# A change to a kernel

A Trainium2 kernel in Tile. Each change is traced through the code before it is run; then its result is given, and at the end why.

## The inputs

From the reference program:

~~~python
D_MODEL = 1024
BATCH = 1
SEQ = 256
DEPTH = 1
MIX_WIDTH = D_MODEL
MLA_WIDTH = MIX_WIDTH // 2
RET_WIDTH = MIX_WIDTH - MLA_WIDTH
MLA_HEADS = 4
MLA_NOPE_DIM = 128
MLA_ROPE_DIM = 64
MLA_QK_DIM = MLA_NOPE_DIM + MLA_ROPE_DIM
MLA_V_DIM = MLA_WIDTH // MLA_HEADS
MLA_Q_RANK = 256
MLA_KV_RANK = 128
Q_BLOCK = 128
RET_HEADS = 4
RET_HEAD_DIM = RET_WIDTH // RET_HEADS
RET_CHUNK = 128
MEM_TOKENS = 256
CROSS_HEADS = 4
CROSS_HEAD_DIM = D_MODEL // CROSS_HEADS
N_GROUPS = 4
EXPERTS_PER_GROUP = 8
N_EXPERTS = N_GROUPS * EXPERTS_PER_GROUP
TOP_K = 2
EXPERT_FF = 256
ROPE_BASE = 10000.0
EPS = 1e-6
NEG_INF = -1e30
IN_SPLITS = (MLA_Q_RANK, MLA_KV_RANK, MLA_ROPE_DIM, RET_WIDTH, RET_WIDTH, RET_WIDTH, RET_WIDTH)
IN_COLS = sum(IN_SPLITS)
DEPTH_2 = 2
HEAD_DIM = 64
FOX_HEADS = 8
FOX_WIDTH = FOX_HEADS * HEAD_DIM
POOL_GROUPS = 4
POOL_WINDOWS = (2, 4, 8, 16)
POOL_WIDTH = D_MODEL - FOX_WIDTH
POOL_GROUP_DIM = POOL_WIDTH // POOL_GROUPS
RWKV_HEADS = D_MODEL // HEAD_DIM
def setup_inputs(seed=0):
    out = dict(first_inputs(seed))
    for name, value in second_inputs(seed + 1).items():
        if name != "x":
            out[name + "_2"] = value
    return out
def setup_inputs(seed=0):
    import zlib
    import numpy as np
    out = dict(_drawn_inputs(seed))
    spreads = {}
    factors = {'mla_q_norm_g': 7.082,
     'mla_kv_norm_g': 8.0,
     'mla_q_qk_g': 8.0,
     'mla_k_qk_g': 8.0,
     'ret_gn_g': 13.815,
     'cross_norm_g': 8.0,
     'mem_norm_g': 4.01,
     'cross_q_qk_g': 4.271,
     'cross_k_qk_g': 4.673,
     'hy_f_bias_2': 21.808,
     'hy_q_gain_2': 118.944,
     'hy_k_gain_2': 123.4,
     'rw_k_k_2': 200.0,
     'rw_ln_b_2': 200.0,
     'moe_norm_g': 8.0,
     'router_b_group': 8.0,
     'router_b_expert': 8.0,
     'ffn_norm_2': 3.246,
     'hy_pool_scale_2': 33.063,
     'rw_w0_2': 3.654,
     'rw_w1_2': 8.0,
     'rw_w2_2': 8.0,
     'rw_a0_2': 2.776,
     'rw_a1_2': 3.354,
     'rw_a2_2': 3.321,
     'rw_k_a_2': 20.662,
     'rw_r_k_2': 2.979,
     'rw_ln_w_2': 44.842}
    for name, (base, spread) in spreads.items():
        noise = np.random.default_rng([zlib.crc32(name.encode()), seed]).standard_normal(out[name].shape)
        drawn = base * np.exp(spread * noise) if base else spread * noise
        out[name] = __import__('jax').numpy.asarray(drawn.astype(out[name].dtype))
    for name, factor in factors.items():
        out[name] = (out[name] * factor).astype(out[name].dtype)
    return out
~~~

## The kernel

This version passes the check below. Parts that the changes do not touch are left out, as marked.

~~~python
import math
from contextlib import ExitStack
import numpy as np
import concourse.bass as bass
import concourse.tile as tile
from concourse import mybir
F32 = mybir.dt.float32
F32R = mybir.dt.float32r
I32 = mybir.dt.int32
AF = mybir.ActivationFunctionType
ALU = mybir.AluOpType
AX = mybir.AxisListType
PSUM = bass.MemoryType.PSUM
P = 128
D = 1024
T = 256
# ... lines 17 to 19 left out
CW = 1024
def make_consts():
# ... lines 22 to 30 left out
    for h in range(4):
        lg = math.log1p(-(2.0 ** (-5 - h)))
        ret.append(np.where(t >= j, np.exp((t - j) * lg) * (128 ** -0.5), 0.0))
    c["ret"] = np.concatenate(ret, axis=1).astype(f32)
    c["ones"] = np.ones((P, P), dtype=f32)
    c["strict"] = (i[:, None] < i[None, :]).astype(f32)
    c["iota"] = np.tile(np.concatenate([np.arange(32), 4 - np.arange(4), 8 - np.arange(8)])[None, :], (P, 1)).astype(f32)
    c["incl"] = np.concatenate([(i[:, None] <= i[None, :]), np.ones((P, P))], axis=1).astype(f32)
    c["sel8"] = np.repeat(np.eye(8), P, axis=1).astype(f32)
    pool = []
    tt = np.arange(T)
    for w in (2, 4, 8, 16):
        m = ((tt[None, :] >= tt[:, None]) & (tt[None, :] < tt[:, None] + w)) / np.minimum(tt[None, :] + 1.0, w) - np.eye(T)
# ... lines 44 to 67 stand in the diff
        self.h = []
        for k in range(0, nk, 4):
            n = min(4, nk - k)
            self.h.append(
                [
                    b.pp.tile([P, n * T], F32R, tag=f"{tag}{s}", bufs=bufs, name=b.nm(tag)).rearrange("p (k c) -> p k c", k=n)
# ... lines 74 to 76 left out
    def k(self, k, lo=0, hi=T):
        return [self.h[k // 4][s][:, k % 4, lo:hi] for s in range(2)]
    def blk(self, k, n, lo=0, hi=T):
# ... lines 80 to 82 left out
        self.f, self.k0 = f, k0
    def k(self, k, lo=0, hi=T):
        return self.f.k(self.k0 + k, lo, hi)
class Block:
    def __init__(self, ctx, tc, I, C, out, dbg=None, phases="ABCDEFG"):
        self.ctx, self.tc, self.nc, self.I, self.C, self.out = ctx, tc, tc.nc, I, C, out
        self.dbg = dbg or {}
        e = ctx.enter_context
        self.cp = e(tc.tile_pool(name="cp", bufs=1))
        self.wp = e(tc.tile_pool(name="wp", bufs=1))
        self.ap = e(tc.tile_pool(name="ap", bufs=1))
        self.small = e(tc.tile_pool(name="small", bufs=1))
# ... lines 95 to 101 stand in the diff
            with tc.tile_pool(name="pM", bufs=1) as self.pm:
                if "A" in phases:
                    with tc.tile_pool(name="pA", bufs=1) as self.pp:
                        x = self.phase_a(x, "B" in phases)
                    self.dump("xA", x)
                if "B" in phases:
                    with tc.tile_pool(name="pB", bufs=1) as self.pp:
# ... lines 109 to 112 left out
        if "C" in phases:
            with tc.tile_pool(name="pC", bufs=1) as self.pp:
                x = self.phase_c(x)
            self.dump("xC", x)
        for l, (a, b) in enumerate(("DE", "FG")):
            if a in phases:
                with tc.tile_pool(name="p" + a, bufs=1) as self.pp:
                    x = (self.phase_d, self.phase_f)[l](x)
                self.dump("x" + a, x)
            if b in phases:
                with tc.tile_pool(name="p" + b, bufs=1) as self.pp:
# ... lines 124 to 130 left out
    def nm(self, s="t"):
        self.n += 1
        return f"{s}_{self.n}"
    def t(self, shape, tag, bufs=1, dt=F32):
        pool = self.small if shape[-1] * (shape[1] if len(shape) > 2 else 1) <= 32 else self.pp
        return pool.tile(list(shape), dt, tag=tag, bufs=bufs, name=self.nm(tag))
    def s2(self, n, p=P):
        return self.pp.tile([P, 512], F32, tag="s2", bufs=self.n2, name=self.nm("s2"))[:p, :n]
    def s4(self, n, p=P):
        return self.pp.tile([P, 1024], F32, tag="s4", bufs=self.n4, name=self.nm("s4"))[:p, :n]
    def psa(self, w=512):
        return self.pa.tile([P, 512], F32, tag="acc", name=self.nm("acc"))[:, :w]
    def psb(self, w=512, p=P):
        return self.pb.tile([P, 512], F32, tag="ps", name=self.nm("ps"))[:p, :w]
# ... lines 145 to 147 left out
    def dump_tm(self, name, ap, dst=None):
        if name in self.dbg:
            self.nc.sync.dma_start(self.dbg[name].rearrange("(t p) n -> p t n", p=P), ap)
    def mm(self, out, lhsT, rhs, start, stop):
        self.nc.tensor.matmul(out, lhsT, rhs, start=start, stop=stop, skip_group_check=True)
    def mm3(self, out, a, b, start, stop):
        self.mm(out, a[0], b[0], start, False)
        self.mm(out, a[0], b[1], False, False)
        self.mm(out, a[1], b[0], False, stop)
    def tr(self, out, in_):
        k = in_.shape[0]
        self.nc.tensor.transpose(out, in_, self.ident[:k, :k])
    def act(self, out, in_, func=AF.Copy, **kw):
        self.nc.scalar.activation(out, in_, func, **kw)
    def tt(self, out, a, b, op):
        self.nc.vector.tensor_tensor(out, a, b, op)
    def stt(self, out, a, s, b, op0=ALU.mult, op1=ALU.mult):
        self.nc.vector.scalar_tensor_tensor(out, a, s, b, op0, op1)
    def ts(self, out, a, s1, s2=None, op0=ALU.mult, op1=None):
        if op1 is None:
            self.nc.vector.tensor_scalar(out, a, s1, None, op0)
        else:
            self.nc.vector.tensor_scalar(out, a, s1, s2, op0, op1)
    def rstd(self, ssq, scale, eps, bufs=2):
# ... lines 172 to 177 left out
    def split(self, src, tag="f", bufs=2):
        shape = list(src.shape)
# ... lines 180 to 187 left out
    def split_to(self, a, b, src):
        self.nc.scalar.copy(a, src)
        self.tt(b, src, a.bitcast(F32), ALU.subtract)
    def vec_b(self, ap, n, tag="vb", bufs=1):
        v = self.pp.tile([P, n], F32, tag=tag, bufs=bufs, name=self.nm(tag))
        self.nc.gpsimd.dma_start(v, ap.partition_broadcast(P))
        return v
    def wchunk(self, w, k0, nk, c0, ncol):
        r = self.wp.tile([P, CW], F32, tag="w", bufs=NRAW, name=self.nm("w"))
        r = r[:, : nk * ncol].rearrange("p (k c) -> p k c", k=nk)
        self.nc.sync.dma_start(r, w[k0 * P : (k0 + nk) * P, c0 : c0 + ncol].rearrange("(k p) c -> p k c", p=P))
# ... lines 199 to 210 stand in the diff
        for k0 in range(0, nk, step):
            kk = min(step, nk - k0)
            w12 = self.wsplit(self.wchunk(w, k0, kk, c0, ncol))
            for k in range(kk):
                for t in range(2):
# ... lines 216 to 222 stand in the diff
        for t in range(2):
            evac(t, ps[t])
    def consts(self):
        nc = self.nc
        self.k = {}
        for name in ("ident", "causal", "invf"):
            a = self.C[name]
            tl = self.cp.tile(list(a.shape), F32, name="c_" + name)
            nc.scalar.dma_start(tl, a)
            self.k[name] = tl
        self.ident = self.k["ident"]
        self.mhalf = self.cp.tile([P, 16], F32, name="mhalf")
# ... lines 235 to 239 left out
    def to_fm(self, src, nk, f, t, k0=0):
        for b in range(0, nk, 4):
            m = min(4, nk - b)
            ps = self.psb(m * P)
            for j in range(m):
                self.tr(ps[:, j * P : (j + 1) * P], src[:, (b + j) * P : (b + j + 1) * P])
            pv = ps.rearrange("p (k c) -> p k c", k=m)
            self.split_to(*f.blk(k0 + b, m, t * P, (t + 1) * P), pv)
    def new_f(self, nk=8, tag="f", bufs=None):
# ... lines 249 to 261 left out
    def ssq_heads(self, src, H, W):
        sq = (self.s2 if H * W <= 512 else self.s4)(H * W).rearrange("p (h w) -> p h w", h=H)
        self.act(sq, src, AF.Square)
        ss = self.t([P, 16], "ssh", 4)[:, :H]
        self.nc.vector.tensor_reduce(ss, sq, AX.X, ALU.add)
        return ss
# ... lines 268 to 278 left out
        kk = self.t([P, 2, n], "angk", 1)
        self.ts(kk, ang, 1.0 / (2 * math.pi))
        magic = 12582912.0
        self.ts(kk, kk, magic, op0=ALU.add)
        self.ts(kk, kk, magic, op0=ALU.subtract)
# ... lines 284 to 293 left out
        self.act(cos, ang, AF.Sin, scale=0.5)
# ... lines 295 to 309 left out
    def softmax(self, ps, n, H, scale, diag=None):
# ... lines 311 to 321 left out
        nm = self.t([P, 8], "nmx", 4)[:, :H]
# ... lines 323 to 333 left out
        nc, I = self.nc, self.I
# ... lines 335 to 358 left out
        kT = self.t([P, 4, T], "rkT", 1)
        def rope_fm(dst):
            def go(t, ps):
                r = self.s2(512).rearrange("p (h n) -> p h n", h=4)
                self.rope(r, ps.rearrange("p (h w) -> p h w", h=4), t, 64, 4, 32)
                pt = self.psb(512)
                for h in range(4):
                    self.tr(pt[:, h * P : (h + 1) * P], r[:, h, :])
                self.act(dst[:, :, t * P : (t + 1) * P], pt.rearrange("p (h c) -> p h c", h=4))
            return go
        self.lin_tm(f, W, 448, 512, 8, rope_fm(qT))
        mix = self.mla(cb, fc, gqq, gkk)
# ... lines 371 to 382 left out
            def go(t, ps):
                self.tt(y[:, t, c * 512 : (c + 1) * 512], ps, x[:, t, c * 512 : (c + 1) * 512], ALU.add)
# ... lines 385 to 389 left out
        nc, I = self.nc, self.I
        mix = self.new_f()
# ... lines 392 to 453 left out
        scale = 192.0 ** -0.5
# ... lines 455 to 492 left out
        ps = self.psb(512)
# ... lines 494 to 509 left out
        def go(t, ps):
            pv = ps.rearrange("p (h w) -> p h w", h=2)
            r = self.rstd(self.ssq_heads(pv, 2, 256), 1.0 / 256, EPS)
            n = self.s2(512)
            for h in range(2):
                self.stt(n[:, h * 256 : (h + 1) * 256], pv[:, h, :], r[:, h : h + 1], gain)
            pt = self.psb(512)
            for j in range(4):
                self.tr(pt[:, j * P : (j + 1) * P], n[:, j * P : (j + 1) * P])
            self.act(dst[:, 4 * c : 4 * c + 4, t * P : (t + 1) * P], pt.rearrange("p (h c) -> p h c", h=4))
        return go
    def memory(self):
        nc, I = self.nc, self.I
# ... lines 523 to 535 left out
        nc, I = self.nc, self.I
# ... lines 537 to 543 left out
        for h0 in (0, 2):
# ... lines 545 to 566 left out
        nc, I = self.nc, self.I
        NB = 9
        ones, strict, iota = (self.pp.tile([P, n], F32, name="c_" + k) for k, n in (("ones", P), ("strict", P), ("iota", 44)))
# ... lines 570 to 596 left out
        lg = self.pp.tile([P, 2, 36], F32, name="lg")
# ... lines 598 to 613 left out
        A, G = self.route(lg, bb, iota)
# ... lines 615 to 725 left out
    def route(self, lg, bb, iota):
# ... lines 727 to 751 left out
        gs = first_max(gbi, 4, 32, "gm")
# ... lines 753 to 756 left out
        sel = []
# ... lines 758 to 782 left out
        A, G = tl("A", 2, 32), tl("G", 2, 32)
        for src, dst in ((o1, A), (w, G)):
# ... lines 785 to 792 left out
    def lin_fm(self, f, w, c0, ncol, nk, evac):
        for j in range(0, ncol, 256):
            ps = self.psb(512)
            for k0 in range(0, nk, 4):
                kk = min(4, nk - k0)
                w12 = self.wsplit(self.wchunk(w, k0, kk, c0 + j, 256))
                self.fm_acc(ps, w12, f, k0, kk, nk)
            evac(j // 256, ps)
    def fm_acc(self, ps, w12, f, k0, kk, nk):
        for k in range(kk):
# ... lines 803 to 809 stand in the diff
                )
    def phase_d(self, x):
        nc, I = self.nc, self.I
        I = {k[:-2]: v for k, v in I.items() if k.endswith("_2")}
        gq = self.vec_b(I["hy_q_gain"][0], 64, "gq", 1)
        gk = self.vec_b(I["hy_k_gain"][0], 64, "gk", 1)
        fb = self.vec_b(I["hy_f_bias"][0], 8, "fb", 1)
        sel = self.t([8, 8 * P], "sel8", 1)
        nc.gpsimd.dma_start(sel, self.C["sel8"])
# ... lines 819 to 828 left out
        W = I["hy_w_in"][0]
        qT = self.t([P, 4, T], "qT", 1)
        kT = self.t([P, 4, T], "kT", 1)
        def head_evac(dst, g):
            def go(t, ps):
                pv = ps.rearrange("p (h w) -> p h w", h=8)
# ... lines 835 to 839 left out
                pt = self.psb(512)
# ... lines 841 to 854 left out
        pc = self.psb(T, 8)
# ... lines 856 to 861 left out
        sg = self.t([P, 4, T], "sg", 1)
# ... lines 863 to 892 left out
        for h0 in range(0, 8, 4):
            po = self.psb(512)
# ... lines 895 to 903 left out
        for g in range(0, 4, 2):
            pp = self.psb(512)
            for j in range(2):
                us = [u[:, k, (g + j) * P : (g + j + 1) * P] for k in range(2)]
                self.mm(pp[:, j * T : (j + 1) * T], us[0], band[:, g + j, :T], True, False)
                self.mm(pp[:, j * T + P : (j + 1) * T], us[1], band[:, g + j, T:], False, True)
            pl = self.s2(512)
            self.act(pl, pp)
            pm = self.psb(512)
            for j in range(2):
                self.mm(pm[:, j * T : (j + 1) * T], pw[:, g + j, :], pl[:, j * T : (j + 1) * T], True, True)
            for j in range(2):
                src = pm[:, j * T : (j + 1) * T]
                s = psc[:, g + j : g + j + 1]
                o1, o2 = o.k(4 + g + j)
                self.act(o1, src, AF.Copy, scale=s)
                self.stt(o2, src, s, o1.bitcast(F32), ALU.mult, ALU.subtract)
        return self.lin_res(o, I["hy_w_out"][0], x)
# ... lines 922 to 935 stand in the diff
        self.tr(pm, mr)
        mu = self.t([P, 48], "mu", 1)
# ... lines 938 to 944 stand in the diff
            xn = self.s4(D)
            ss = self.t([P, 1], "ss", 4)
            self.act(xn, x[:, t, :], AF.Square, accum_out=ss)
            r = self.rstd(ss, 1.0 / D, EPS)
            self.stt(xn, x[:, t, :], r, gb)
            for b in range(0, 8, 4):
                ps = self.psb(512)
                for j in range(4):
                    self.tr(ps[:, j * P : (j + 1) * P], xn[:, (b + j) * P : (b + j + 1) * P])
                self.act(hF[:, b : b + 4, 1 + t * P : 1 + (t + 1) * P], ps.rearrange("p (k c) -> p k c", k=4))
        def mix(i):
            f = self.new_f()
            for b in (0, 4):
                xm = self.s4(D).rearrange("p (k c) -> p k c", k=4)
                for k in range(4):
                    c = i * 8 + b + k
                    self.act(xm[:, k, :], hF[:, b + k, 1:], AF.Copy, scale=mu1[:, c : c + 1])
                    self.stt(xm[:, k, :], hF[:, b + k, :T], mu[:, c : c + 1], xm[:, k, :], ALU.mult, ALU.add)
                self.split_to(*f.blk(b, 4), xm)
            return f
        def rows(ap, n, extra=None):
            r = self.wp.tile([P, CW], F32, tag="w", bufs=NRAW, name=self.nm("w"))
            nc.sync.dma_start(r[:n], ap)
            m = n
# ... lines 969 to 1214 stand in the diff
        wg, wu, wd = (I[f"ffn_w_{n}_2"][l] for n in ("gate", "up", "down"))
        f = self.norm_fm([x[:, 0, :], x[:, 1, :]], I["ffn_norm_2"][l])
        F = wg.shape[1]
        acc = [self.psa(512) for _ in range(4)]
        n = F // 256
        for c in range(n):
            pg, pu = self.psb(512), self.psb(512)
            for ps, w in ((pg, wg), (pu, wu)):
# ... lines 1223 to 1225 left out
            self.act(h, pg, AF.Silu)
            self.tt(h, h, pu, ALU.mult)
            hv = h.rearrange("p (b c) -> p b c", b=2)
            h12 = self.split(hv, "h", 2)
            for b in range(2):
                w12 = self.wsplit(self.wchunk(wd, 2 * c + b, 1, 0, D))
                for t in range(2):
                    for m in range(2):
# ... lines 1234 to 1240 stand in the diff
        for t in range(2):
            for m in range(2):
                sl = slice(m * 512, (m + 1) * 512)
                self.tt(x[:, t, sl], acc[2 * t + m], x[:, t, sl], ALU.add)
        return x
    def group_norm(self, ps, H, W, eps):
# ... lines 1247 to 1255 left out
        for h in range(H):
            sl = slice(h * W, (h + 1) * W)
# ... lines 1258 to 1265 left out
def kernel(**inputs):
# ... lines 1267 to 1269 left out
    arrays, I, C = {}, {}, {}
# ... lines 1271 to 1273 left out
        I[name] = nc.dram_tensor(f"in_{name}_dram", a.shape, mybir.dt.from_np(a.dtype), kind="ExternalInput").ap()
    for name, a in make_consts().items():
        arrays[f"c_{name}_dram"] = a
        C[name] = nc.dram_tensor(f"c_{name}_dram", a.shape, mybir.dt.from_np(a.dtype), kind="ExternalInput").ap()
# ... lines 1278 to 1283 left out
~~~

## The check

Each version is built for the chip and then run in the instruction-level simulator with its race detector on. The run must end, and the outputs must be finite and agree with the reference within bounds. A version can fail by a data race, a semaphore race, a deadlock, NaN or inf, wrong values, a read of memory that it has not written, or a refusal by the build. The simulator fills memory that was never written with NaN and refuses most reads of bytes that still belong to an earlier tile. Tile gives a tile its slot at its first write; tiles of one tag take their slots in the order in which the code first writes them, while other ready work may be reordered; a deadlock over slots is found when the kernel is built.

## Change 1, to the kernel above

~~~diff
--- before.py
+++ after.py
@@ -44,24 +44,24 @@
         pool += [m[:P], m[P:, P:]]
     c["pool"] = np.concatenate(pool, axis=1).astype(f32)
     es = math.exp(-0.5)
-    ch = i // 64
-    same = ch[:, None] == ch[None, :]
-    c["cum"] = (-es * (same & (i[:, None] <= i[None, :])) + es * (same & (i[:, None] % 64 <= 31))).astype(f32)
-    d0, d1 = np.zeros((P, 3)), np.zeros((P, 3))
-    for n in range(3):
-        g0, g1 = n * 64, n * 64 + 64
-        for tok in range(T):
-            if (g0 + 32 <= tok < g0 + 64) or (g1 <= tok < g1 + 32):
-                (d0 if tok < P else d1)[tok % P, n] = -es
-    c["dsum"] = np.concatenate([d0, d1], axis=1).astype(f32)
+    j65 = np.arange(65)
+    cum = np.zeros((P, 2, 65))
+    for q in range(2):
+        u = i - 64 * q
+        inside = ((u >= 0) & (u < 64))[:, None]
+        cum[:, q, :] = inside * (es * (u[:, None] <= 31) - es * (u[:, None] < j65[None, :]))
+    c["cum"] = cum.reshape(P, 130).astype(f32)
     s64, t64 = (i % 64)[:, None], np.arange(64)[None, :]
-    up, upi = (s64 < t64), (s64 <= t64)
-    c["gmask"] = np.concatenate([up, upi], axis=1).astype(f32)
-    c["lmask"] = (s64 > t64).astype(f32)
-    lv = [(s64 // (2 * m) == t64 // (2 * m)) & (s64 // m % 2 == 0) & (t64 // m % 2 == 1) for m in (1, 2, 4, 8, 16, 32)]
-    lv.append((s64 // 2 == t64 // 2) & (s64 % 2 == 1) & (t64 % 2 == 0))
-    c["levels"] = np.concatenate(lv, axis=1).astype(f32)
-    c["eye64"] = np.tile(np.eye(64), (2, 1)).astype(f32)
+    low = (i < 64)[:, None]
+    c["gmask"] = np.concatenate(
+        [(low if q == 0 else ~low) & (s64 < t64) if half == 0 else (s64 <= t64) for q in range(2) for half in range(2)], axis=1
+    ).astype(f32)
+    sel = np.zeros((P, 8, 16))
+    for n in range(8):
+        sel[:64, n, 2 * n] = 1
+        sel[64:, n, 2 * n + 1] = 1
+    c["sel"] = sel.reshape(P, P).astype(f32)
+    c["selT"] = np.concatenate([sel[:, n, :].T for n in range(8)], axis=1).astype(f32)
     return {k: np.ascontiguousarray(v) for k, v in c.items()}
 class Feat:
     def __init__(self, b, nk, tag, bufs):
@@ -95,7 +95,7 @@
         self.pa = e(tc.tile_pool(name="pa", bufs=4, space=PSUM))
         self.pb = e(tc.tile_pool(name="pb", bufs=4, space=PSUM))
         self.n = 0
-        self.n2, self.n4, self.nf, self.nw = 8, 4, 4, 3
+        self.n2, self.n4, self.nf, self.nw, self.sw = 8, 4, 4, 3, 1024
         self.consts()
         x = self.load_x()
         if "A" in phases or "B" in phases:
@@ -199,12 +199,18 @@
         return r
     def wsplit(self, r):
         nk, ncol = r.shape[1], r.shape[2]
-        a = self.pp.tile([P, CW], F32R, tag="w1", bufs=self.nw, name=self.nm("w1"))
-        b = self.pp.tile([P, CW], F32R, tag="w2", bufs=self.nw, name=self.nm("w2"))
-        a = a[:, : nk * ncol].rearrange("p (k c) -> p k c", k=nk)
-        b = b[:, : nk * ncol].rearrange("p (k c) -> p k c", k=nk)
-        self.split_to(a, b, r)
-        return a, b
+        step = max(1, self.sw // ncol)
+        out = []
+        for k0 in range(0, nk, step):
+            n = min(step, nk - k0)
+            w = max(self.sw, ncol)
+            ab = [
+                self.pp.tile([P, w], F32R, tag=f"w{s}", bufs=self.nw, name=self.nm("ws"))[:, : n * ncol].rearrange("p (k c) -> p k c", k=n)
+                for s in (1, 2)
+            ]
+            self.split_to(*ab, r[:, k0 : k0 + n, :])
+            out += [[ab[0][:, j, :], ab[1][:, j, :]] for j in range(n)]
+        return out
     def lin_tm(self, f, w, c0, ncol, nk, evac):
         ps = [self.psa(ncol) for _ in range(2)]
         step = min(nk, CW // ncol)
@@ -216,7 +222,7 @@
                     self.mm3(
                         ps[t],
                         f.k(k0 + k, t * P, (t + 1) * P),
-                        [w12[s][:, k, :] for s in range(2)],
+                        w12[k],
                         k0 + k == 0,
                         k0 + k == nk - 1,
                     )
@@ -803,7 +809,7 @@
             for b in range(2):
                 self.mm3(
                     ps[:, b * T : (b + 1) * T],
-                    [w12[s][:, k, b * P : (b + 1) * P] for s in range(2)],
+                    [w[:, b * P : (b + 1) * P] for w in w12[k]],
                     f.k(k0 + k),
                     k0 + k == 0 and b == 0,
                     k0 + k == nk - 1,
@@ -922,14 +928,16 @@
     def phase_f(self, x):
         nc = self.nc
         I = {k[3:-2]: v[0] for k, v in self.I.items() if k.startswith("rw_")}
-        self.n2, self.n4, self.nf, self.nw = 5, 3, 3, 2
+        self.n2, self.n4, self.nf, self.nw, self.sw = 5, 2, 3, 3, 512
         c_ = {}
-        for n in ("cum", "dsum", "gmask", "lmask", "levels", "eye64"):
+        for n in ("cum", "gmask", "sel"):
             c_[n] = self.pp.tile(list(self.C[n].shape), F32, name="c_" + n)
             nc.gpsimd.dma_start(c_[n], self.C[n])
-        k8 = lambda: self.pp.tile([P, 2048], F32, tag="k8", bufs=11, name=self.nm("k8"))
+        k8 = lambda w=2048: self.pp.tile([P, 2080], F32, tag="k8", bufs=8, name=self.nm("k8"))[:, :w]
         tm = lambda: k8().rearrange("p (t d) -> p t d", t=2)
-        fmt = lambda: k8().rearrange("p (t h c) -> p t h c", t=2, h=16)
+        k4 = lambda n: self.pp.tile([P, D], F32, tag="k4", bufs=11, name=self.nm(n))
+        k32 = lambda n: k4(n).rearrange("p (a b) -> p a b", a=32)
+        fmt = lambda: k8().rearrange("p (i c t) -> p i c t", i=8, c=4)
         mr = self.s2(P, 48)
         nc.gpsimd.dma_start(mr, I["mu"].rearrange("i (k p) -> (i k) p", p=P))
         pm = self.psb(48)
@@ -938,7 +946,18 @@
         mu1 = self.t([P, 48], "mu1", 1)
         nc.vector.tensor_copy(mu, pm)
         self.ts(mu1, mu, -1.0, 1.0, ALU.mult, ALU.add)
-        hF = self.pp.tile([P, 8 * 257], F32, name="hF").rearrange("p (k c) -> p k c", k=8)
+        def columns(names):
+            r = self.s2(P, 8 * len(names))
+            for n, name in enumerate(names):
+                v = I[name] if len(I[name].shape) == 1 else I[name].rearrange("h c -> (h c)")
+                nc.gpsimd.dma_start(r[8 * n : 8 * n + 8], v.rearrange("(k p) -> k p", p=P))
+            pc = self.psb(8 * len(names))
+            self.tr(pc, r)
+            o = self.pp.tile([P, 8 * len(names)], F32, name="cols")
+            nc.vector.tensor_copy(o, pc)
+            return [o[:, 8 * n : 8 * n + 8] for n in range(len(names))]
+        a0c, kkc, kac, rkc = columns(("a0", "k_k", "k_a", "r_k"))
+        hF = k8(8 * 257).rearrange("p (k c) -> p k c", k=8)
         nc.vector.memset(hF[:, :, 0:1], 0.0)
         gb = self.vec_b(self.I["mix_norm_2"][1], D, "s4", self.n4)
         for t in range(2):
@@ -969,246 +988,279 @@
             if extra is not None:
                 nc.sync.dma_start(r[n : n + 1], extra.unsqueeze(0))
                 m = n + 1
-            a = self.pp.tile([P, CW], F32R, tag="w1", bufs=self.nw, name=self.nm("w1"))[:m]
-            b = self.pp.tile([P, CW], F32R, tag="w2", bufs=self.nw, name=self.nm("w2"))[:m]
-            self.split_to(a, b, r[:m])
-            return a, b
-        def small_split(n):
-            return [self.pp.tile([P, T], F32R, tag=f"lo{s}", bufs=2, name=self.nm("lo"))[:n] for s in range(2)]
-        def lora(f, w1, w2, bias, func, out, ofunc):
+            cut = self.wsplit(r.rearrange("p (k c) -> p k c", k=2))
+            return [[q[:m] for q in ab] for ab in cut]
+        def small_split(n, tag="lo", bufs=1):
+            return [self.pp.tile([P, T], F32R, tag=f"{tag}{s}", bufs=2 if tag == "lg" else 1, name=self.nm(tag))[:n] for s in range(2)]
+        def low_rank(f, w1, func, n):
             ps = self.psb(T, 64)
             w12 = self.wsplit(self.wchunk(w1, 0, 8, 0, 64))
             for k in range(8):
-                self.mm3(ps, [w12[s][:, k, :] for s in range(2)], f.k(k), k == 0, k == 7)
-            u = self.s2(T, 65)
-            nc.vector.memset(u[64:65], 1.0)
+                self.mm3(ps, w12[k], f.k(k), k == 0, k == 7)
+            u = self.s2(T, n)
+            if n > 64:
+                nc.vector.memset(u[64:n], 1.0)
             self.act(u[:64], ps, func)
-            us = small_split(65)
+            us = small_split(n)
             self.split_to(us[0], us[1], u)
-            w2s = rows(w2, 64, bias)
-            for t in range(2):
-                for c in range(2):
-                    po = self.psb(512)
-                    sl = slice(c * 512, (c + 1) * 512)
-                    self.mm3(po, [q[:, t * P : (t + 1) * P] for q in us], [q[:, sl] for q in w2s], True, True)
-                    self.act(out[:, t, sl], po, ofunc)
+            return us
+        us = low_rank(mix(1), I["w1"], AF.Tanh, 65)
+        ws = rows(I["w2"], 64, I["w0"])
         sg = tm()
-        lora(mix(1), I["w1"], I["w2"], I["w0"], AF.Tanh, sg, AF.Sigmoid)
-        av = tm()
-        lora(mix(4), I["a1"], I["a2"], I["a0"], AF.Copy, av, AF.Sigmoid)
-        cu = tm()
         for t in range(2):
             for c in range(2):
-                pc = self.psb(512)
-                sl = slice(c * 512, (c + 1) * 512)
-                self.mm(pc, c_["cum"], sg[:, t, sl], True, True)
-                nc.vector.tensor_copy(cu[:, t, sl], pc)
-        pd = self.psb(48)
-        for h in range(16):
-            for q in range(2):
-                for t in range(2):
-                    self.mm(pd[64 * q : 64 * q + 64, 3 * h : 3 * h + 3], sg[:, t, h * 64 : (h + 1) * 64], c_["dsum"][:, 3 * t : 3 * t + 3], t == 0, t == 1)
-        Dx = self.pp.tile([P, 16, 3], F32, name="Dx")
-        self.act(Dx, pd.rearrange("p (h c) -> p h c", h=16), AF.Exp)
-        e1 = tm()
-        for t in range(2):
-            self.stt(e1[:, t, :], sg[:, t, :], math.exp(-0.5), cu[:, t, :], ALU.mult, ALU.add)
-            self.act(e1[:, t, :], e1[:, t, :], AF.Exp)
-        def to_heads(dst, src, t, c):
-            pt = self.psb(512)
-            for h in range(8):
-                for q in range(2):
-                    r = slice(64 * q, 64 * q + 64)
-                    self.mm(pt[r, h * 64 : (h + 1) * 64], src[r, h * 64 : (h + 1) * 64], self.ident[r, r], True, True)
-            self.act(dst[:, t, 8 * c : 8 * c + 8, :], pt.rearrange("p (h c) -> p h c", h=8))
-        bM, kM = tm(), tm()
-        aT, bT, kT = fmt(), fmt(), fmt()
-        h8 = lambda ap: ap.rearrange("p (h c) -> p h c", h=8)
-        def k_evac(c, kkb, kab):
-            def go(t, ps):
-                sl = slice(c * 512, (c + 1) * 512)
-                kk = self.s2(512)
-                self.tt(kk, ps, kkb, ALU.mult)
-                ss = self.ssq_heads(h8(kk), 8, 64)
-                self.ts(ss, ss, 1e-24, op0=ALU.max)
-                r = self.t([P, 16], "rs_r", 6)[:, :8]
-                nc.gpsimd.tensor_tensor(r, ss, self.mhalf[:, :8], ALU.pow)
-                self.tt(h8(kk), h8(kk), r.unsqueeze(2).broadcast_to([P, 8, 64]), ALU.mult)
-                em = self.s2(512)
-                self.act(em, cu[:, t, sl], AF.Exp, scale=-1.0)
-                at = self.s2(512)
-                self.stt(at, kk, -1.0, e1[:, t, sl], ALU.mult, ALU.mult)
-                to_heads(aT, at, t, c)
-                self.tt(kk, kk, av[:, t, sl], ALU.mult)
-                self.tt(bM[:, t, sl], kk, em, ALU.mult)
-                to_heads(bT, bM[:, t, sl], t, c)
-                am = self.s2(512)
-                self.stt(am, av[:, t, sl], -1.0, kab, ALU.add, ALU.mult)
-                self.stt(am, am, 1.0, ps, ALU.add, ALU.mult)
-                self.tt(kM[:, t, sl], am, em, ALU.mult)
-                to_heads(kT, kM[:, t, sl], t, c)
-            return go
-        f = mix(2)
-        for c in range(2):
-            kkb = self.vec_b(I["k_k"][c * 512 : c * 512 + 512], 512, "vk", 1)
-            kab = self.vec_b(I["k_a"][c * 512 : c * 512 + 512], 512, "va", 1)
-            self.lin_tm(f, I["w_k"], c * 512, 512, 8, k_evac(c, kkb, kab))
-        gm, lm = c_["gmask"], c_["lmask"]
-        AK, X = fmt(), fmt()
-        eye = c_["eye64"].unsqueeze(1).broadcast_to([P, 4, 64])
-        lv = lambda n, m: c_["levels"][:, 64 * n : 64 * n + 64].unsqueeze(1).broadcast_to([P, m, 64])
-        def products(d0, d1, mov, m0, m1):
-            for t in range(2):
-                for h0 in range(0, 16, 4):
-                    ps = self.psb(512)
-                    for h in range(h0, h0 + 4):
-                        for q in range(2):
-                            r = slice(64 * q, 64 * q + 64)
-                            o = (h - h0) * P
-                            self.mm(ps[r, o : o + 64], bT[r, t, h, :], mov[r, t, h, :], True, True)
-                            self.mm(ps[r, o + 64 : o + P], kT[r, t, h, :], mov[r, t, h, :], True, True)
-                    pv = ps.rearrange("p (h x c) -> p x h c", h=4, x=2)
-                    for x_, d, m in ((0, d0, m0), (1, d1, m1)):
-                        self.tt(d[:, t, h0 : h0 + 4, :], pv[:, x_], m, ALU.mult)
-        gmask = lambda n: gm[:, 64 * n : 64 * n + 64].unsqueeze(1).broadcast_to([P, 4, 64])
-        products(X, AK, aT, lv(0, 4), gmask(0))
-        eye8 = c_["eye64"].unsqueeze(1).broadcast_to([P, 8, 64])
-        for g in range(2):
-            gs = slice(8 * g, 8 * g + 8)
-            ly = k8().rearrange("p (x t h c) -> p x t h c", x=2, t=2, h=8)
-            Lm, Y = ly[:, 0], ly[:, 1]
-            M = self.s4(1024).rearrange("p (t h c) -> p t h c", t=2, h=8)
-            def prod(lhs, rhs):
-                def go(t):
-                    ps = self.psb(512)
-                    for h in range(8):
-                        for q in range(2):
-                            r = slice(64 * q, 64 * q + 64)
-                            self.mm(ps[r, h * 64 : h * 64 + 64], lhs(r, t, h), rhs(r, t, h), True, True)
-                    return h8(ps)
-                return go
-            G = lambda ap: (lambda r, t, h: ap[r, t, 8 * g + h, :])
-            Q = lambda ap: (lambda r, t, h: ap[r, t, h, :])
-            for t in range(2):
-                self.tt(Lm[:, t], prod(G(aT), G(bT))(t), lm.unsqueeze(1).broadcast_to([P, 8, 64]), ALU.mult)
-                self.tt(X[:, t, gs], X[:, t, gs], eye8, ALU.add)
-                self.tt(Y[:, t], Lm[:, t], lv(6, 8), ALU.mult)
-                self.tt(Y[:, t], Y[:, t], eye8, ALU.add)
-            for n in range(1, 6):
-                for t in range(2):
-                    self.tt(M[:, t], prod(Q(Lm), G(X))(t), lv(n, 8), ALU.mult)
-                for t in range(2):
-                    px = prod(Q(Y), Q(M))(t)
-                    if n < 5:
-                        py = prod(Q(M), Q(Y))(t)
-                    self.tt(X[:, t, gs], px, X[:, t, gs], ALU.add)
-                    if n < 5:
-                        self.tt(Y[:, t], py, Y[:, t], ALU.add)
-        rT = fmt()
-        bon = self.pp.tile([P, 2, 16], F32, name="bon")
-        def r_evac(c, rkb):
-            def go(t, ps):
-                sl = slice(c * 512, (c + 1) * 512)
-                ep = self.s2(512)
-                self.act(ep, cu[:, t, sl], AF.Exp)
-                rt = self.s2(512)
-                self.tt(rt, ps, ep, ALU.mult)
-                to_heads(rT, rt, t, c)
-                b = self.s2(512)
-                self.tt(b, rt, kM[:, t, sl], ALU.mult)
-                self.tt(b, b, rkb, ALU.mult)
-                nc.vector.tensor_reduce(bon[:, t, 8 * c : 8 * c + 8], h8(b), AX.X, ALU.add)
-            return go
-        f = mix(0)
-        for c in range(2):
-            rkb = self.vec_b(I["r_k"].rearrange("h c -> (h c)")[c * 512 : c * 512 + 512], 512, "vk", 1)
-            self.lin_tm(f, I["w_r"], c * 512, 512, 8, r_evac(c, rkb))
-        RB, RK = fmt(), fmt()
-        products(RB, RK, rT, gmask(1), gmask(1))
-        v = tm()
-        f = mix(3)
-        for c in range(2):
-            self.lin_tm(f, I["w_v"], c * 512, 512, 8, lambda t, ps, c=c: self.act(v[:, t, c * 512 : c * 512 + 512], ps))
-        gt = tm()
+                po = self.psb(512)
+                self.mm3(po, [q[:, t * P : (t + 1) * P] for q in us], ws[c], True, True)
+                self.act(sg[:, t, c * 512 : c * 512 + 512], po, AF.Sigmoid)
+        us = low_rank(mix(4), I["a1"], AF.Copy, 64)
+        ws = rows(I["a2"], 64)
+        av = fmt()
+        for i in range(0, 8, 2):
+            po = self.psb(512)
+            for b in range(2):
+                j = i + b
+                self.mm3(po[:, b * T : (b + 1) * T], [q[:, j % 4 * P : (j % 4 + 1) * P] for q in ws[j // 4]], us, True, True)
+            for b in range(2):
+                self.act(av[:, i + b].rearrange("p c t -> p (c t)"), po[:, b * T : (b + 1) * T], AF.Sigmoid, bias=a0c[:, i + b : i + b + 1])
         f = mix(5)
         pg = self.psb(512)
         for k0 in (0, 4):
             w12 = self.wsplit(self.wchunk(I["g1"], k0, 4, 0, 160))
             for k in range(4):
                 for b, n in ((0, P), (1, 32)):
-                    self.mm3(pg[:n, b * T : (b + 1) * T], [w12[s][:, k, b * P : b * P + n] for s in range(2)], f.k(k0 + k), k0 + k == 0 and b == 0, k0 + k == 7)
-        gs_, gss = [], []
+                    self.mm3(pg[:n, b * T : (b + 1) * T], [w[:, b * P : b * P + n] for w in w12[k]], f.k(k0 + k), k0 + k == 0 and b == 0, k0 + k == 7)
+        gs_ = []
         for b, n in ((0, P), (1, 32)):
             u = self.s2(T, n)
             self.act(u, pg[:n, b * T : (b + 1) * T], AF.Sigmoid)
-            us = small_split(n)
+            us = small_split(n, "lg")
             self.split_to(us[0], us[1], u)
             gs_.append(us)
-            gss.append(rows(I["g2"][b * P : b * P + n, :], n))
+        ep = k8(2080).rearrange("p (i c j) -> p i c j", i=8, c=4)
+        em = k8(2080).rearrange("p (i c j) -> p i c j", i=8, c=4)
+        for t in range(2):
+            for i in range(0, 8, 2):
+                pc = self.psb(260)
+                for b in range(2):
+                    self.mm(pc[:, b * 130 : b * 130 + 130], sg[:, t, (i + b) * P : (i + b + 1) * P], c_["cum"], True, True)
+                pv = pc.rearrange("p (b c j) -> p b c j", b=2, c=2)
+                for d, sc in ((ep, 1.0), (em, -1.0)):
+                    for b in range(2):
+                        self.act(d[:, i + b, 2 * t : 2 * t + 2, :], pv[:, b], AF.Exp, scale=sc)
+        Dc = self.pp.tile([P, 8, 3], F32, name="Dc")
+        self.tt(Dc, ep[:, :, 0:3, 64], em[:, :, 1:4, 0], ALU.mult)
+        def fl(ap):
+            return ap.rearrange("p i c t -> p (i c) t")
+        def p3(ps):
+            return ps.rearrange("p (n t) -> p n t", t=64)
+        ar = [None, fmt()]
+        def r_evac(j, ps):
+            sl = slice(2 * j, 2 * j + 2)
+            self.tt(fl(ar[1][:, sl]), p3(ps), fl(ep[:, sl, :, 1:65]), ALU.mult)
+        self.lin_fm(mix(0), I["w_r"], 0, D, 8, r_evac)
+        kkF, kT = fmt(), fmt()
+        bT = kkF
+        sel = c_["sel"]
+        pss = self.psb(T, 16)
+        pbo = self.psb(T, 16)
+        def k_evac(j, ps):
+            sl = slice(2 * j, 2 * j + 2)
+            sq, am, bo = self.s2(512), self.s2(512), self.s2(512)
+            for b in range(2):
+                i = 2 * j + b
+                bs = slice(b * T, (b + 1) * T)
+                self.act(kkF[:, i].rearrange("p c t -> p (c t)"), ps[:, bs], AF.Copy, scale=kkc[:, i : i + 1])
+                self.act(sq[:, bs], ps[:, bs], AF.Square, scale=kkc[:, i : i + 1])
+                self.mm(pss, sel[:, 16 * i : 16 * i + 16], sq[:, bs], i == 0, i == 7)
+                self.ts(am[:, bs], av[:, i].rearrange("p c t -> p (c t)"), -1.0, kac[:, i : i + 1], ALU.add, ALU.mult)
+            self.stt(am, am, 1.0, ps, ALU.add, ALU.mult)
+            self.tt(fl(kT[:, sl]), p3(am), fl(em[:, sl, :, 1:65]), ALU.mult)
+            for b in range(2):
+                i = 2 * j + b
+                bs = slice(b * T, (b + 1) * T)
+                f2 = lambda ap: ap[:, i].rearrange("p c t -> p (c t)")
+                self.stt(bo[:, bs], f2(ar[1]), rkc[:, i : i + 1], f2(kT), ALU.mult, ALU.mult)
+                self.mm(pbo, sel[:, 16 * i : 16 * i + 16], bo[:, bs], i == 0, i == 7)
+        self.lin_fm(mix(2), I["w_k"], 0, D, 8, k_evac)
+        ar[0] = fmt()
+        selT = self.s4(D, 16)
+        nc.gpsimd.dma_start(selT, self.C["selT"])
+        nr = self.pp.tile([16, T], F32, name="nr")
+        self.act(nr, pss, AF.Sqrt)
+        self.ts(nr, nr, 1e-12, op0=ALU.max)
+        nc.vector.reciprocal(nr, nr)
+        for j in range(4):
+            sl = slice(2 * j, 2 * j + 2)
+            pn = self.psb(512)
+            for b in range(2):
+                self.mm(pn[:, b * T : (b + 1) * T], selT[:, (2 * j + b) * P : (2 * j + b + 1) * P], nr, True, True)
+            kk = fl(kkF[:, sl])
+            self.tt(kk, kk, p3(pn), ALU.mult)
+            self.stt(fl(ar[0][:, sl]), kk, -1.0, fl(ep[:, sl, :, 0:64]), ALU.mult, ALU.mult)
+            self.tt(kk, kk, fl(av[:, sl]), ALU.mult)
+            self.tt(kk, kk, fl(em[:, sl, :, 1:65]), ALU.mult)
+        bo16 = self.pp.tile([16, T], F32, name="bo16")
+        nc.vector.tensor_copy(bo16, pbo)
+        bon = self.pp.tile([P, 2, 16], F32, name="bon")
+        pt = self.psb(32)
+        for t in range(2):
+            self.tr(pt[:, 16 * t : 16 * t + 16], bo16[:, t * P : (t + 1) * P])
+        nc.vector.tensor_copy(bon, pt.rearrange("p (t h) -> p t h", t=2))
+        fv = mix(3)
+        G = [k8().rearrange("p (h x) -> p h x", h=16) for _ in range(4)]
+        Lc = k32("Lc")
+        Lo = k32("Lo")
+        Ks = lambda q: slice(64 * q, 64 * q + 64)
+        Us = lambda q: slice(64 - 64 * q, 128 - 64 * q)
+        gm = c_["gmask"]
+        for hh in range(2):
+            rh = slice(64 * hh, 64 * hh + 64)
+            pl = self.psb(512).rearrange("p (n s) -> p n s", n=16)
+            for p in range(2):
+                for q in range(2):
+                    c = 2 * p + q
+                    for i0 in (0, 4):
+                        ps = self.psb(512).rearrange("p (n x) -> p n x", n=4)
+                        for i in range(i0, i0 + 4):
+                            for rows_, lhs in ((Us(q), bT), (Ks(q), kT)):
+                                for x_ in range(2):
+                                    self.mm(ps[rows_, i - i0, 64 * x_ : 64 * x_ + 64], lhs[rh, i, c, :], ar[x_][rh, i, c, :], True, True)
+                        u0 = Us(q).start
+                        h0 = 2 * i0 + hh
+                        for b in range(2):
+                            r = slice(u0 + 32 * b, u0 + 32 * b + 32)
+                            self.act(Lc[r, 16 * p + h0 : 16 * p + h0 + 7 : 2, :], ps[r, :, 32 * b : 32 * b + 32])
+                        m = gm[:, P * q : P * q + P].unsqueeze(1).broadcast_to([P, 4, P])
+                        self.tt(G[c][:, h0 : h0 + 7 : 2, :], ps, m, ALU.mult)
+                    for i in range(8):
+                        r = slice(Us(q).start + 32, Us(q).start + 64)
+                        self.mm(pl[r, 8 * p + i, :], ar[0][rh, i, c, 32:64], bT[rh, i, c, 0:32], True, True)
+            for q in range(2):
+                r = slice(Us(q).start + 32, Us(q).start + 64)
+                for p in range(2):
+                    self.act(Lo[r, 16 * p + hh : 16 * p + 16 : 2, :], pl[r, 8 * p : 8 * p + 8, :])
+        BK = [k4("BK") for c in range(3)]
+        for c in range(3):
+            for i0 in (0, 4):
+                ps = self.psb(512)
+                for i in range(i0, i0 + 4):
+                    for rows_, src in ((Us(c % 2), bT), (Ks(c % 2), kT)):
+                        self.mm(ps[rows_, (i - i0) * P : (i - i0 + 1) * P], src[:, i, c, :], self.ident, True, True)
+                self.act(BK[c][:, i0 * P : (i0 + 4) * P], ps)
+        Ll = k32("Ll")
+        nc.vector.transpose(Ll, Lc.rearrange("p n t -> p t n"))
+        Xl = k32("Xl")
+        nc.gpsimd.memset(Xl, 0.0)
+        nc.gpsimd.memset(Xl.rearrange("p a b -> p (a b)")[:, 0 : 1024 : 33], 1.0)
+        for t in range(1, 32):
+            pr = self.s4(t * t).rearrange("p (a b) -> p a b", a=t)
+            self.tt(pr, Xl[:, 0:t, 0:t].rearrange("p j s -> p s j"), Ll[:, t, 0:t].unsqueeze(1).broadcast_to([P, t, t]), ALU.mult)
+            nc.vector.tensor_reduce(Xl[:, t, 0:t], pr, AX.X, ALU.add)
+        XC = k32("XC")
+        YC = k32("YC")
+        nc.vector.transpose(XC.rearrange("p n t -> p t n"), Xl)
+        nc.vector.transpose(YC.rearrange("p n s -> p s n"), Xl.rearrange("p t s -> p s t"))
+        X = k8().rearrange("p (n t) -> p n t", n=32)
+        P1 = Ll
+        for q in range(2):
+            b0 = slice(Us(q).start, Us(q).start + 32)
+            b1 = slice(Us(q).start + 32, Us(q).start + 64)
+            nc.gpsimd.memset(X[b1, :, 0:32], 0.0)
+            self.act(X[b0, :, 0:32], XC[b0])
+            self.act(X[b1, :, 32:64], XC[b1])
+            for lhs, rk_, rhs, dst in ((Lo, b1, XC, P1[b0]), (YC, b0, P1, X[b0, :, 32:64])):
+                for n0 in (0, 16):
+                    ps = self.psb(512).rearrange("p (n s) -> p n s", n=16)
+                    for n in range(16):
+                        self.mm(ps[b0, n, :], lhs[rk_, n0 + n, :], rhs[rk_, n0 + n, :], True, True)
+                    nc.vector.tensor_copy(dst[:, n0 : n0 + 16, :], ps[b0])
+        UV = [k4("UV") for c in range(4)]
+        for c in range(4):
+            nc.gpsimd.memset(UV[c][Us(c % 2)], 0.0)
+        def v_evac(c):
+            def go(t, ps):
+                for q in range(2):
+                    self.act(UV[2 * t + q][Ks(q), c * 512 : c * 512 + 512], ps[Ks(q)])
+            return go
+        for c in range(2):
+            self.lin_tm(fv, I["w_v"], c * 512, 512, 8, v_evac(c))
+        gt = tm()
+        gss = [rows(I["g2"][b * P : b * P + n, :], n) for b, n in ((0, P), (1, 32))]
         for t in range(2):
             for c in range(2):
                 po = self.psb(512)
                 for b in range(2):
-                    self.mm3(po, [q[:, t * P : (t + 1) * P] for q in gs_[b]], [q[:, c * 512 : c * 512 + 512] for q in gss[b]], b == 0, b == 1)
+                    self.mm3(po, [q[:, t * P : (t + 1) * P] for q in gs_[b]], gss[b][c], b == 0, b == 1)
                 self.act(gt[:, t, c * 512 : c * 512 + 512], po)
-        S = self.pp.tile([P, 1024], F32, name="S")
-        lnw = self.vec_b(I["ln_w"], D, "s4", self.n4)
-        lnb = self.vec_b(I["ln_b"], D, "s4", self.n4)
+        Rp = [k4("R") for q in range(2)]
+        for q in range(2):
+            nc.gpsimd.memset(Rp[q][Ks(q)], 0.0)
+        Sc = self.pp.tile([P, 8, 64], F32, name="Sc")
+        S = None
         o = self.new_f()
         for p in range(2):
             ys = [self.psa(512) for _ in range(2)]
             for q in range(2):
-                n = 2 * p + q
-                r = slice(64 * q, 64 * q + 64)
-                r2 = slice(64 - 64 * q, 128 - 64 * q)
-                for c in range(2):
-                    hs = range(8 * c, 8 * c + 8)
-                    cs = lambda h: slice((h - 8 * c) * 64, (h - 8 * c) * 64 + 64)
+                c = 2 * p + q
+                for hb in range(2):
+                    cs = lambda h: slice((h - 8 * hb) * 64, (h - 8 * hb) * 64 + 64)
                     hs_ = lambda h: slice(h * 64, h * 64 + 64)
-                    y = ys[c]
+                    hs = range(8 * hb, 8 * hb + 8)
+                    cc = slice(hb * 512, hb * 512 + 512)
+                    def with_state(out, x_, last):
+                        for i in range(4 * hb, 4 * hb + 4):
+                            self.mm(out[:, (i - 4 * hb) * P : (i - 4 * hb + 1) * P], ar[x_][:, i, c, :], S[:, i, :], False, last and i == 4 * hb + 3)
                     pr = self.psb(512)
                     for h in hs:
-                        self.mm(pr[r, cs(h)], AK[r, p, h, :], v[r, p, hs_(h)], True, n == 0)
-                        if n:
-                            self.mm(pr[r, cs(h)], aT[r, p, h, :], S[r, hs_(h)], False, True)
-                    R = self.s2(512)
-                    self.act(R[r], pr[r])
+                        self.mm(pr[Us(q), cs(h)], G[c][:, h, 0:64], UV[c][:, hs_(h)], h == 8 * hb, c == 0)
+                    if c:
+                        with_state(pr[Us(q)], 0, True)
+                    self.act(Rp[q][Us(q), cc], pr[Us(q)])
                     pu = self.psb(512)
                     for h in hs:
-                        self.mm(pu[r, cs(h)], X[r, p, h, :], R[r, cs(h)], True, True)
-                    U = self.s2(512)
-                    nc.vector.tensor_copy(U[r], pu[r])
-                    if n < 3:
-                        pS = self.psb(512)
-                        for h in hs:
-                            if n:
-                                self.mm(pS[r2, cs(h)], self.ident[r, r], S[r, hs_(h)], True, False)
-                            self.mm(pS[r2, cs(h)], bM[r, p, hs_(h)], U[r, cs(h)], n == 0, False)
-                            self.mm(pS[r2, cs(h)], kM[r, p, hs_(h)], v[r, p, hs_(h)], False, True)
+                        self.mm(pu[Us(q), cs(h)], X[:, 16 * p + h, :], Rp[q][:, hs_(h)], True, True)
+                    nc.vector.tensor_copy(UV[c][Us(q), cc], pu[Us(q)])
+                    y = ys[hb][Ks(q)]
                     for h in hs:
-                        self.mm(y[r, cs(h)], RB[r, p, h, :], U[r, cs(h)], True, False)
-                        self.mm(y[r, cs(h)], RK[r, p, h, :], v[r, p, hs_(h)], False, n == 0)
-                        if n:
-                            self.mm(y[r, cs(h)], rT[r, p, h, :], S[r, hs_(h)], False, True)
-                    if n < 3:
-                        self.tt(
-                            h8(S[r2, c * 512 : c * 512 + 512]),
-                            h8(pS[r2]),
-                            Dx[r2, 8 * c : 8 * c + 8, n].unsqueeze(2).broadcast_to([64, 8, 64]),
-                            ALU.mult,
-                        )
-            for c in range(2):
-                sl = slice(c * 512, (c + 1) * 512)
-                z = self.group_norm(ys[c], 8, 64, 64e-5)
-                self.tt(z, z, lnw[:, sl], ALU.mult)
-                self.tt(z, z, lnb[:, sl], ALU.add)
+                        self.mm(y[:, cs(h)], G[c][:, h, 64:128], UV[c][:, hs_(h)], h == 8 * hb, c == 0)
+                    if c:
+                        with_state(y, 1, True)
+                if c < 3:
+                    pS = self.psb(512)
+                    for h in range(16):
+                        r = slice(64 * (h % 2), 64 * (h % 2) + 64)
+                        self.mm(pS[r, h // 2 * 64 : h // 2 * 64 + 64], BK[c][:, h * 64 : h * 64 + 64], UV[c][:, h * 64 : h * 64 + 64], True, True)
+                    pv = pS.rearrange("p (i v) -> p i v", i=8)
+                    if c:
+                        self.tt(Sc, pv, Sc, ALU.add)
+                        pv = Sc
+                    self.tt(Sc, pv, Dc[:, :, c].unsqueeze(2).broadcast_to([P, 8, 64]), ALU.mult)
+                    S = k4("S").rearrange("p (i v) -> p i v", i=8)
+                    nc.gpsimd.memset(S[0:64, :, 64:128], 0.0)
+                    nc.gpsimd.memset(S[64:128, :, 0:64], 0.0)
+                    self.act(S[0:64, :, 0:64], Sc[0:64])
+                    self.act(S[64:128, :, 64:128], Sc[64:128])
+            h8 = lambda ap: ap.rearrange("p (h c) -> p h c", h=8)
+            for hb in range(2):
+                sl = slice(hb * 512, (hb + 1) * 512)
+                lnw = self.vec_b(I["ln_w"][sl], 512, "s2", self.n2)
+                lnb = self.vec_b(I["ln_b"][sl], 512, "s2", self.n2)
+                z = self.group_norm(ys[hb], 8, 64, 64e-5)
+                self.tt(z, z, lnw, ALU.mult)
+                self.tt(z, z, lnb, ALU.add)
                 bv = self.s2(512)
-                self.tt(h8(bv), h8(v[:, p, sl]), bon[:, p, 8 * c : 8 * c + 8].unsqueeze(2).broadcast_to([P, 8, 64]), ALU.mult)
+                for q in range(2):
+                    self.tt(
+                        h8(bv[Ks(q)]),
+                        h8(UV[2 * p + q][Ks(q), sl]),
+                        bon[Ks(q), p, 8 * hb : 8 * hb + 8].unsqueeze(2).broadcast_to([64, 8, 64]),
+                        ALU.mult,
+                    )
                 self.tt(z, z, bv, ALU.add)
                 self.tt(z, z, gt[:, p, sl], ALU.mult)
-                self.to_fm(z, 4, o, p, 4 * c)
+                self.to_fm(z, 4, o, p, 4 * hb)
         x = self.lin_res(o, I["w_o"], x)
-        self.n2, self.n4, self.nf, self.nw = 8, 4, 4, 3
+        self.n2, self.n4, self.nf, self.nw, self.sw = 8, 4, 4, 3, 1024
         return x
     def ffn(self, x, l):
         nc, I = self.nc, self.I
@@ -1234,7 +1286,7 @@
                         self.mm3(
                             acc[2 * t + m],
                             [h12[s][:, b, t * P : (t + 1) * P] for s in range(2)],
-                            [w12[s][:, 0, m * 512 : (m + 1) * 512] for s in range(2)],
+                            [w[:, m * 512 : (m + 1) * 512] for w in w12[0]],
                             c + b == 0,
                             c == n - 1 and b == 1,
                         )
~~~

### Trace

1. Hunks in order.
- Constants: `cum` becomes [128,130], `gmask` [128,256]; `sel` and `selT` are new; `dsum`, `lmask`, `levels` and `eye64` go.
- `self.sw` is added, 1024 outside phase F and 512 inside.
- `wsplit` returns a list of per-k pairs, cut into tiles of `sw` columns under tags w1/w2.
- `lin_tm`, `fm_acc` and the ffn index the new list.
- `phase_f` is rewritten: k8 has 8 slots of 2080 floats, k4 11 slots, nw 3, n2 5, n4 2; `columns`, `rows` and `low_rank` are new or changed; the chunk recurrence is packed on 128 rows.

2. Does the new `wsplit` shape fit its callers? With sw=1024 and a chunk of kk=4, ncol=256, step is 4, so there is one tile pair and four list entries. `w12[k]` is then a pair of [128,256] slices, and `w[:, b*P:(b+1)*P]` is [128,128]. For wd, ncol=1024, step is 1 and `w12[0]` is one pair, cut at m*512. In `lin_tm` with ncol=512 and sw=512, step is 1, giving two pairs per chunk against nw=3. The second pair's matmuls free their slots in order. These callers agree.

3. Constants. `cum` has 130 columns, and `pc[:, b*130 : b*130+130]` fits `psb(260)`. `gmask` concatenates four 64-column arrays; `gm[:, P*q : P*q+P]` reads 0..127 and 128..255. `sel` is [128,128], and slice 16*i for i=7 ends at 128. `selT` is [16,1024] and lands in `s4(D,16)`. All are in range, and every name used is loaded by the loop over `("cum", "gmask", "sel")` or by the `selT` DMA.

4. k8 slots, 8 of them, in order of first write: hF, sg, av, ep, em, ar[1], kkF and kT fill eight. ar[0] is ninth; is a slot free? sg's last readers are the `cum` matmuls, so its slot returns, while hF stays live for `mix(3)`. G[0..3] need four: hF after `fv = mix(3)`, plus av, ep and em after the normalising loop. X needs one: kkF (bT) and kT end at the BK loop. gt takes the other. The count closes at eight with ar[0], ar[1], four G, X and gt.

5. k4 slots, 11: Lc, Lo, three BK, Ll, Xl, XC, YC make nine. The four UV take two fresh slots, Lc's (dead after the Ll transpose) and Xl's (dead after YC). Rp and S take those of Lo, Ll, XC and YC, all dead after X. Live at the end: 3+4+2 and two S, which is 11. Enough.

6. Loader of low-rank weights, first call: `us = low_rank(mix(1), I["w1"], AF.Tanh, 65)`, then `ws = rows(I["w2"], 64, I["w0"])`. In `rows`, `r` is a [128,1024] tile of tag w. `nc.sync.dma_start(r[:n], ap)` writes partitions 0..63, and `nc.sync.dma_start(r[n : n + 1], extra.unsqueeze(0))` writes partition 64, so m=65. The removed line was `self.split_to(a, b, r[:m])`. The new one is `cut = self.wsplit(r.rearrange("p (k c) -> p k c", k=2))`, with no `[:m]` before the split. Does `wsplit` narrow it? It calls `self.split_to(*ab, r[:, k0 : k0 + n, :])`: all 128 partitions. `split_to` runs `self.nc.scalar.copy(a, src)` and a tensor_tensor over the same source.

7. Who writes partitions 65..127 of this `r`? The printed body of `rows` holds two DMAs and no memset. Tag w in pool wp is a rotating tag that `wchunk` fills on 128 partitions in earlier phases, so the slot carries an earlier tile's bytes on those 63 partitions; if the slot were fresh they would be NaN. In either case the copy reads bytes that this tile has not written. `[[q[:m] for q in ab] for ab in cut]` trims only the results, after the read, so the bad rows never enter a matmul and no NaN or wrong value follows from them. The read itself remains, on every schedule. The call `rows(I["a2"], 64)` repeats it with m=64, and the g2 call with n=32 again.

8. Could a build deadlock come before that? `gss = [rows(...) for ...]` makes 2+2 pairs of w1/w2 with nw=3. The fourth pair, gss[1][1], needs a slot. gss[0][0] is released by the t=0,c=0 and t=1,c=0 matmuls. Written order places t=0,c=1 in between; its b=0 half needs only gss[0][1] and can first-write its `po`. Its b=1 half needs the fourth pair. The t=1,c=0 matmuls need only gss[0][0] and gss[1][0], and their `po` is the third of four "ps" slots, so as other ready work they may go ahead and free both pairs. Under a scheduler that reorders ready work this resolves; it is a real but smaller risk.

9. PSUM in the recurrence. `pr[Us(q)]` gets start only at h == 8*hb. By the Trainium skill's PSUM page that clears the bits over the bank on the quadrants written; later heads touch fresh columns and overwrite, then `with_state` adds on set bits. `ys[hb][Ks(q)]` opens once per q on its own two quadrants. pss and pbo hold two of the four "ps" slots through `lin_fm`, in their own banks, leaving two for the work tiles. This closes.

10. Partial tiles later. Lo is written only on quadrants `b1` and read as lhs on `b1`. P1 is written and read on `b0`. Lc is filled by both q, both b, all 32 n. `X[b1, :, 0:32]` is cleared, and its three other blocks are filled. `Rp[q][Ks(q)]` is cleared and `Us(q)` is written per hb before `pu` reads that half. UV's `Us` half is cleared before `pr` multiplies it, and its `Ks` half comes from `v_evac`. These all have writers.

11. Operand legality. GpSimd touches only SBUF in its memsets; DVE operations such as `self.tt(kk, kk, p3(pn), ...)` take one PSUM input. Matmul outputs start at 0, 32, 64 or 96. The total SBUF use cannot be formed from the printed lines.

12. Weighing: the read in `rows` past the 65 written partitions is certain and meets the simulator's refusal at the first low-rank load of phase F. The four-against-three slots of gss are second, since ready matmuls can free them. The forecast is a refused read of bytes not written by their tile.

Verdict before the run: it reads memory that it has not written, or goes out of bounds (chance of passing: 9 in 100).

### Result

The version read memory that it had not written, or went out of bounds.

~~~text
RuntimeError: Attempt to read data for sbuf tensor w_1363_6672 (id: 1144) accessed memory that's potentially conflicting with
  - w_1315_6430 (line 196, 
~~~

## Trying a fix

Trace step 7 found this fault: `w_1363_6672` (id 1144) is likely the partially filled `r` of `rows`; `w_1315_6430` is the earlier `wchunk` tile from line 196, its bytes reread. The message is cut there. Both `wsplit` source and destinations must narrow to `m` partitions.

~~~diff
--- before.py
+++ after.py
@@ -206,5 +206,5 @@
             w = max(self.sw, ncol)
             ab = [
-                self.pp.tile([P, w], F32R, tag=f"w{s}", bufs=self.nw, name=self.nm("ws"))[:, : n * ncol].rearrange("p (k c) -> p k c", k=n)
+                self.pp.tile([P, w], F32R, tag=f"w{s}", bufs=self.nw, name=self.nm("ws"))[: r.shape[0], : n * ncol].rearrange("p (k c) -> p k c", k=n)
                 for s in (1, 2)
             ]
@@ -989,6 +989,5 @@
                 nc.sync.dma_start(r[n : n + 1], extra.unsqueeze(0))
                 m = n + 1
-            cut = self.wsplit(r.rearrange("p (k c) -> p k c", k=2))
-            return [[q[:m] for q in ab] for ab in cut]
+            return self.wsplit(r[:m].rearrange("p (k c) -> p k c", k=2))
         def small_split(n, tag="lo", bufs=1):
             return [self.pp.tile([P, T], F32R, tag=f"{tag}{s}", bufs=2 if tag == "lg" else 1, name=self.nm(tag))[:n] for s in range(2)]
~~~

The split now reads only the 65, 64, 128 or 32 partitions that the DMAs of `rows` write, and its outputs have the same height. `wchunk` tiles keep all 128 partitions. Slot counts and space are unchanged, and the build already got past the four pairs of `gss` against three slots. The remaining risk is a later fault in the rewritten recurrence that the stopped run never reached. Chance of passing: 77 in 100.

The patched version passed the check.

The run confirms that the narrowed read closes the fault; the patched version was not run on a chip. It cures the fault and gives up no overlap and no part of the change. "must narrow" is too strong for the pair: clearing the whole of `r` in `rows` before its DMAs would also have given every row that is read a writer, though that was not run. The two hunks ran together, so neither is proven alone.

## Why change 1 failed

By the check's own description, most reads of bytes that still belong to an earlier tile are refused; it names no exception for results that are dropped later. Before the change these lines were protected by `self.split_to(a, b, r[:m])`. The fault is one that the checker refuses; on a chip (not run) the code suggests no wrong value from it, since each partition's result stays in its row, and `q[:m]` drops the bad rows before any matmul.

The trace in hindsight. Steps 6 and 7 decided it and hold. Step 7's first alternative, an earlier tile's bytes rather than NaN, is what the message shows. Step 12 placed the refusal at the first low-rank load of phase F; which call of `rows` it was is likely but not shown. Step 8 named a second risk in `gss`; the patched version leaves those lines as they are and passed, so the build resolves them. Step 11 left the SBUF total open because lines are left out; the patched version settles that the space suffices.

To carry over. When a helper that worked on a row-limited slice is replaced by a shared one, check whether the limit is applied before the read or only to the result, and count the partitions that the DMAs write.
